# A change to a kernel

A Trainium2 kernel in raw Bass. Each change is traced through the code before it is run; then its result is given, and at the end why.

## The inputs

From the reference program:

~~~python
D_MODEL = 1024
BATCH = 1
SEQ = 2048
DEPTH = 1
DEC_BATCH = 8
DEC_SEQ = 8
PAST_LEN = 8192
PAGE_SIZE = 128
N_HEADS = 8
N_KV_HEADS = 2
HEAD_DIM = 64
GQA_GROUP = N_HEADS // N_KV_HEADS
N_IDX_HEADS = 8
D_IDX = 64
TOPK_MAX = 256
HGRN_HEADS = 4
HGRN_DK = 128
HGRN_DV = 128
HGRN_CHUNK = 64
NUM_BUCKETS = 32
MAX_EXACT = 16
MAX_DISTANCE = 128
ATTN_WIDTH = N_HEADS * HEAD_DIM
HGRN_WIDTH = HGRN_HEADS * HGRN_DV
MIX_WIDTH = ATTN_WIDTH + HGRN_WIDTH
D_FF = 4 * D_MODEL
QUERY_BLOCK = 128
EPS = 1e-6
kernel_name = "hymba_dsa_hgrn2_sandwich_step"
_drawn_inputs = setup_inputs
def setup_inputs(seed: int = 0) -> dict:
    key = jax.random.key(seed)
    ks = jax.random.split(key, 24)
    n_pages = PAST_LEN // PAGE_SIZE
    used = DEC_BATCH * n_pages
    n_phys = used + max(1, used // 4)
    proj = sum(_split_sizes())
    def nrm(k, shape, scale=1.0):
        return jax.random.normal(k, shape, dtype=jnp.float32) * scale
    def gain(k, shape):
        return 1.0 + nrm(k, shape, 0.02)
    page_table = jax.random.permutation(ks[0], n_phys)[:used].reshape(DEC_BATCH, n_pages).astype(jnp.int32)
    return {
        "x_prompt": nrm(ks[1], (BATCH, SEQ, D_MODEL)),
        "x_sample": nrm(ks[2], (DEC_BATCH, DEC_SEQ, D_MODEL)),
        "cache_k": nrm(ks[3], (DEPTH, n_phys, PAGE_SIZE, N_KV_HEADS, HEAD_DIM)),
        "cache_v": nrm(ks[4], (DEPTH, n_phys, PAGE_SIZE, N_KV_HEADS, HEAD_DIM)),
        "cache_idx_k": nrm(ks[5], (DEPTH, n_phys, PAGE_SIZE, D_IDX)),
        "state_hgrn": nrm(ks[6], (DEPTH, DEC_BATCH, HGRN_HEADS, HGRN_DK, HGRN_DV), 0.5),
        "page_table": page_table,
        "rel_bias": nrm(ks[7], (NUM_BUCKETS, N_HEADS), 0.5),
        "hgrn_lb_logits": nrm(ks[8], (DEPTH + 1, HGRN_HEADS * HGRN_DK)),
        "norm_pre_mix": gain(ks[9], (DEPTH, D_MODEL)),
        "norm_post_mix": gain(ks[10], (DEPTH, D_MODEL)),
        "norm_pre_mlp": gain(ks[11], (DEPTH, D_MODEL)),
        "norm_post_mlp": gain(ks[12], (DEPTH, D_MODEL)),
        "w_in": nrm(ks[13], (DEPTH, D_MODEL, proj), D_MODEL ** -0.5),
        "w_out": nrm(ks[14], (DEPTH, MIX_WIDTH, D_MODEL), MIX_WIDTH ** -0.5),
        "hgrn_out_norm": gain(ks[15], (DEPTH, HGRN_WIDTH)),
        "w_up": nrm(ks[16], (DEPTH, D_MODEL, D_FF), D_MODEL ** -0.5),
        "w_down": nrm(ks[17], (DEPTH, D_FF, D_MODEL), D_FF ** -0.5),
    }
def setup_inputs(seed=0):
    import zlib
    import numpy as np
    out = dict(_drawn_inputs(seed))
    spreads = {}
    factors = {'norm_post_mix': 10.737,
     'norm_pre_mlp': 37.81,
     'norm_post_mlp': 61.421,
     'hgrn_out_norm': 10.901,
     'rel_bias': 3.639,
     'cache_k': 3.232}
    for name, (base, spread) in spreads.items():
        noise = np.random.default_rng([zlib.crc32(name.encode()), seed]).standard_normal(out[name].shape)
        drawn = base * np.exp(spread * noise) if base else spread * noise
        out[name] = __import__('jax').numpy.asarray(drawn.astype(out[name].dtype))
    for name, factor in factors.items():
        out[name] = (out[name] * factor).astype(out[name].dtype)
    return out
~~~

## The kernel

This version passes the check below. Parts that the changes do not touch are left out, as marked.

~~~python
import math
from contextlib import ExitStack
import numpy as np
import concourse.bass as bass
from concourse import mybir
F32 = mybir.dt.float32
F32R = mybir.dt.float32r
BF16 = mybir.dt.bfloat16
I32 = mybir.dt.int32
ALU = mybir.AluOpType
ACT = mybir.ActivationFunctionType
AX = mybir.AxisListType
D = 1024
T = 2048
NS, TS = 8, 8
TA = T + NS * TS
P = 128
KD = D // P
HEADS, KVH, DH = 8, 2, 64
GROUP = HEADS // KVH
IH, DI = 8, 64
RH, DK = 4, 128
FF = 4 * D
PAST, PAGE = 8192, 128
# ... lines 25 to 27 left out
BUCKETS, MAX_EXACT, MAX_DIST = 32, 16, 128
C_Q, C_K, C_V, C_QI, C_KI, C_WI, C_RQ, C_RF, C_RI, C_RG, PROJ = np.cumsum(
# ... lines 30 to 33 left out
SKEW = 3 * P
LEVELS = 7
LEAST_K = 1e-37
ST = 512
NST = T // ST
class Chain:
    def __init__(self, eng, sem, base=0):
        self.eng, self.sem, self.base, self.n = eng, sem, base, 0
# ... lines 42 to 45 left out
def memory(nc, ctx):
    def sb(name, shape, dt=F32):
        return ctx.enter_context(nc.sbuf_tensor(name, shape, dt))
    def ps(name, shape, dt=F32):
        return ctx.enter_context(nc.psum_tensor(name, shape, dt))
    def sem(name):
        return nc.alloc_semaphore(name)
    return sb, ps, sem
# ... lines 54 to 56 left out
def projections(nc, io, sc, head):
    RAW = 3
# ... lines 59 to 67 left out
    with ExitStack() as ctx:
        sb, ps, sem = memory(nc, ctx)
# ... lines 70 to 73 left out
        ident = sb("identA", [P, P])
# ... lines 75 to 102 left out
        h_rdy, turned, h_hi, h_lo = sem("a_h"), sem("a_hTps"), sem("a_hThi"), sem("a_hTlo")
        sq_s, rs_s, rs_s_in, hs_rdy, turned_s, hs_hi, hs_lo = (sem(f"a_s_{n}") for n in ("sq", "rs", "rsin", "h", "ps", "hi", "lo"))
# ... lines 105 to 129 left out
        def wait_unit(eng, i, kind, n):
            if n < 3:
                eng.wait_ge(u_done, 3 * (NK * i + KINDS.index(kind)) + n + 1)
            else:
                eng.wait_ge(w_used, unit(i, kind, 3) + 1)
        def wait_sample(eng, kind):
            eng.wait_ge(s_done, KINDS.index(kind) + 1)
        def flat(a):
            return a.rearrange("p c t -> p (c t)")
        with nc.Block() as block:
            @block.sync
            def _(sp):
                cols = io["w_in"][0].rearrange("(k p) c -> p k c", p=P)
                def load(g):
# ... lines 144 to 155 left out
                    else:
                        c0 = {"rq": C_RQ, "rf": C_RF, "qi": C_QI, "ri": C_RI, "rg": C_RG}[kind]
                        sp.dma_start(raw[:, b, :].rearrange("p (k c) -> p k c", k=2), cols[:, own, c0:c0 + ST]).then_inc(w_in[b], 16)
# ... lines 159 to 226 left out
                sp.dma_start(ident[:, :], io["ident"]).then_inc(ident_in, 16)
# ... lines 228 to 258 left out
            def _(pool):
                pool.dma_start(xs[:, :], io["x_sample"].rearrange("b t (o d) -> (b t) o d", o=1)[:, 0, :]).then_inc(xs_in, 16)
                for i in range(1, NST):
                    pool.wait_ge(turned, KD * i)
# ... lines 263 to 284 left out
            def _(act):
# ... lines 286 to 306 left out
                def turned_high(i, k, b):
                    act.wait_ge(turned, KD * i + k + 1)
# ... lines 309 to 336 left out
                def sample(p):
                    def turned_rows(kind):
                        act.wait_ge(sT_ps, KINDS.index(kind) + 1)
# ... lines 340 to 344 left out
                    if p == 9:
                        act.wait_ge(sT_ps, KINDS.index("rg") + 1)
# ... lines 347 to 427 left out
            def _(dve):
# ... lines 429 to 459 left out
                def leave(i, kind, n):
                    wait_unit(dve, i, kind, n)
                    z = acc[:, bank(i, kind, n), :]
                    if kind == "kv":
# ... lines 464 to 466 left out
                        dve.sem_inc(kv_rdy, 1)
# ... lines 468 to 503 left out
                def sample(p):
                    if p == 4:
                        dve.wait_ge(sT_ps, 1)
                        keys_values(kvst_s, acc[0:SR, bank_s("kv"), :])
                        dve.sem_inc(kv_s_rdy, 1)
# ... lines 509 to 547 left out
                dve.sem_inc(lb_exp, 1)
# ... lines 549 to 601 left out
            def _(pe):
# ... lines 603 to 608 left out
                def turn(i, k, b):
                    for t in range(4):
                        mm = pe.transpose(acc[:, b, t * P:(t + 1) * P], xt[:, t, k * P:(k + 1) * P], ident[:, :])
                    mm.then_inc(turned, 1)
# ... lines 613 to 643 left out
                for t in range(4):
                    pe.wait_ge(h_rdy, t + 1)
                    for k in range(KD):
                        mm = pe.transpose(acc[:, k, t * P:(t + 1) * P], xt[:, t, k * P:(k + 1) * P], ident[:, :])
                        if t == 3:
                            mm.then_inc(turned, 1)
                for i in range(NST):
                    h = aT[:, i % 2, :, :, :]
                    for p in range(PER):
# ... lines 653 to 684 left out
                        if p in (5, 6):
                            c0 = 0 if p == 5 else 256
# ... lines 687 to 699 left out
                        if i == END - 1 and p == 18:
                            pe.wait_ge(hs_rdy, 1)
                            for k in range(KD):
                                pe.transpose(acc[:, 7, k * SR:(k + 1) * SR], xs[:, k * P:(k + 1) * P], ident[0:SR, 0:SR]).then_inc(turned_s, 1)
# ... lines 704 to 715 left out
def recurrence_prompt(nc, io, sc, gidx, gkv, ahead, head):
# ... lines 717 to 721 left out
    with ExitStack() as ctx:
        sb, ps, sem = memory(nc, ctx)
        qt, kt, bt, bk, vt, gt = (head[n] for n in ("r_q", "r_k", "r_b", "b_less_log_k", "r_v", "r_g"))
        ident, joined, second = (head[n] for n in ("identR", "level_mask_joined", "level_masks_second"))
# ... lines 726 to 734 left out
        S = sb("state", [P, RH, P])
# ... lines 736 to 738 left out
        lv = ps("levels", [P, 4, RH * P])
        pT, pO, pS = ps("kd_T", [P, RH * P]), ps("o", [P, 2, RH * P]), ps("s_new", [P, RH * P])
# ... lines 741 to 772 left out
        with nc.Block() as block:
            @block.sync
            def _(sp):
                def turned(dst, src, g, par, done):
                    sp.dma_start(dst[:, par, :, :], sc[src][:, :, bass.ds(g * P, P)].rearrange("h p t -> p h t")).then_inc(done[par], 16)
                def load_k(g, par):
                    turned(kt, "rkT", g, par, k_in)
                def load_b(g, par):
                    turned(bk, "rbkT", g, par, b_in)
                    turned(bt, "rbT", g, par, b_in)
                def load_qv(g, par):
                    turned(qt, "rqT", g, par, qv_in)
# ... lines 785 to 789 left out
                def store(g, par):
                    sp.wait_ge(mix_rdy, RH * g + RH)
                    sp.sem_inc(spare, 1)
                    sp.dma_start(sc["mix"][bass.ds(g * P, P), 512:1024],
                                 mx[:, par, :, :].rearrange("p h v -> p (h v)")).then_inc(mix_out[par], 16)
                for par in range(2):
                    sp.sem_inc(k_in[par], 16)
                    sp.sem_inc(b_in[par], 32)
                    sp.sem_inc(qv_in[par], 32)
                    sp.sem_inc(gate_rdy[par], 16)
                def index_inputs(r2):
                    if r2 == 0:
                        for dst, n in (("identX", "ident"), ("same_query", "same_query"), ("unseen", "unseen_new")):
# ... lines 803 to 805 left out
                    wsrc = sc["wi"][T:TA, :].rearrange("(j q) h -> h q j", q=TS)
                    for h in range(IH):
# ... lines 808 to 812 left out
                def next_inputs(g, par, before=None):
                    sp.wait_ge(lv_done, SLOTS * g + 1)
                    sp.sem_inc(spare, 1)
                    load_k(g + 2, par)
                    sp.wait_ge(exp_done, LEVELS * g + LEVELS)
                    sp.sem_inc(spare, 1)
# ... lines 819 to 823 left out
                    sp.sem_inc(spare, 1)
# ... lines 825 to 843 left out
            def _(pool):
                def body(g, j, par):
                    pool.wait_ge(b_in[par], 32 * j + 32)
                    pool.sem_inc(spare, 1)
                    for n in range(1, LEVELS):
# ... lines 849 to 854 left out
                        _, bs, ref = halves(flat(bt[:, par, :, :]), l)
# ... lines 856 to 870 left out
            def _(act):
# ... lines 872 to 887 left out
                def body(g, j, par):
                    first = isinstance(g, int) and g == 0
                    def decayed(h):
                        return act.activation(kd[:, h, :], bk[:, par, h, :], ACT.Exp, bias=bt[:, par, h, P - 1:P], scale=-1.0)
# ... lines 892 to 894 left out
                    act.activation(eb[:, par, :, :], bt[:, par, :, :], ACT.Exp).then_inc(eb_done, 1)
# ... lines 896 to 899 left out
                    for h in range(RH):
                        act.activation(X[:, ORDER[0], h * P:h * P + H], bk[:, par, h, 0:H], ACT.Exp, bias=bt[:, par, h, H - 1:H], scale=-1.0)
                        i = act.activation(X[:, ORDER[0], h * P + H:(h + 1) * P], bt[:, par, h, H:P], ACT.Exp, bias=mid[:, par, h:h + 1])
# ... lines 903 to 926 left out
            def _(dve):
# ... lines 928 to 930 left out
                dve.sem_inc(mix_out[1], 16)
# ... lines 932 to 941 left out
                def root_one(g):
                    dve.wait_ge(rs_done, 3 * g + 3)
                    dve.sem_inc(spare, 1)
                    dve.tensor_tensor(st[:, 2, :], st[:, 2, :], st[:, 1, :], ALU.mult).then_inc(vy_rdy, 1)
                def root_two(g):
                    dve.wait_ge(vy_rdy, g + 1)
                    dve.sem_inc(spare, 1)
                    dve.scalar_tensor_tensor(st[:, 3, :], st[:, 2, :], -3.0, st[:, 3, :], ALU.add, ALU.mult).then_inc(root_rdy, 1)
                def mix(g, j, par):
# ... lines 951 to 953 left out
                    dve.sem_inc(spare, 1)
# ... lines 955 to 957 left out
                def middle(g, j, par):
                    dve.wait_ge(b_in[par], 32 * j + 32)
                    dve.tensor_scalar(mid[:, par, :], bt[:, par, :, P // 2 - 1], -1.0, None, ALU.mult).then_inc(mid_rdy, 1)
                def body(g, j, par):
                    first = isinstance(g, int) and g == 0
                    q = qt[:, par, :, :]
                    def pick(slot):
                        dve.wait_ge(lv_done, SLOTS * g + slot + 1)
                        dve.wait_ge(cp_done, SLOTS * g + slot)
                        dve.sem_inc(spare, 1)
# ... lines 968 to 1020 left out
            def _(pe):
                def body(g, j, par):
# ... lines 1023 to 1040 left out
                    for slot in range(1, SLOTS):
# ... lines 1042 to 1047 left out
                        if slot == 3:
                            pe.wait_ge(kd_rdy, g + 1)
                            pe.wait_ge(kdn_rdy, g)
                            for h in range(RH):
                                kdt = pe.transpose(pT[:, h * P:(h + 1) * P], kd[:, h, :], ident[:, :])
# ... lines 1053 to 1068 left out
NT = T // P
FIRST = TOPK // P
SEARCHED = list(range(FIRST, NT))
NSRCH = len(SEARCHED)
# ... lines 1073 to 1075 left out
def split_search():
    cost, mine = {"dve": 4400.0, "act": 5500.0}, {"dve": [], "act": []}
    for i in sorted(SEARCHED, key=lambda i: -WIDTH[i]):
# ... lines 1079 to 1081 left out
        mine[who].append(i)
# ... lines 1083 to 1090 left out
HEAD_BYTES = 4 * sum(math.prod(shape[1:]) for _, shape, _ in HEAD_TILES)
def attention(nc, io, sc, head):
    with ExitStack() as ctx:
        sb, _, _ = memory(nc, ctx)
# ... lines 1095 to 1098 left out
        with ExitStack() as place:
            at = memory(nc, place)[0]
            at("ahead_skip", [P, SOFF[NT] + NEWC + 2 * T + 4 * IH * P + NT * IH + 3 * P + 64])
# ... lines 1102 to 1105 left out
        with ExitStack() as place:
# ... lines 1107 to 1109 left out
            entry = {"near": probs[:, 1, 1, :].rearrange("p (h w) -> p h w", h=HEADS),
                     "q": probs[:, 1, 2, 0:HEADS * P].rearrange("p (h t) -> p h t", h=HEADS),
                     "k": probs[:, 1, 2, HEADS * P:].rearrange("p (n t) -> p n t", n=KVH),
                     "v": probs[:, 1, 3, :].rearrange("p (i n d) -> p i n d", i=NT, n=KVH),
                     "ident": at("identP", [P, P])[:, :], "fold": at("foldP", [P, DH])[:, :]}
        own_semaphores(nc, recurrence_prompt, io, sc, gidx, gkv, ahead, head)
        with ExitStack() as pctx:
            score = memory(nc, pctx)[0]("score", [P, SOFF[NT]])
            with ExitStack() as sctx:
                sb = memory(nc, sctx)[0]
                score_s = sb("scoreS", [P, NEWC])
                first = {n: sb(n, shape, dt) for n, shape, dt in (
                    ("kiT", [P, T], F32), ("ki_high", [P, T], F32R), ("qi_rows", [P, 2, IH, P], F32), ("qi_parts", [P, 2, IH, P], F32R),
                    ("wi", [P, NT, IH], F32), ("later", [P, P], I32), ("bits", [P, 32], I32), ("bits_negated", [P, 32], I32),
                    ("fold", [P, P], F32), ("fold_twice", [P, P], F32))}
                own_semaphores(nc, index_sample, io, sc, score_s, gidx, first, ahead)
                own_semaphores(nc, score_prompt_and_search_sample, io, sc, score, score_s, keep, first)
                own_semaphores(nc, mark_sample, io, score_s, bad_s, keep)
            own_semaphores(nc, attend_sample_and_search_prompt, io, sc, bad_s, gkv, score, keep)
            own_semaphores(nc, mark_prompt_and_recur_sample, io, sc, score, keep, entry)
        own_semaphores(nc, attend_prompt, io, sc, probs, entry)
def load_index_queries(eng, sc, qr, n, done):
    i, b = SEARCHED[n], n % 2
    for half in range(2):
        src = sc["qiT"][:, 64 * half:64 * half + 64, i * P:(i + 1) * P].rearrange("b p t -> p b t")
        for r in range(0, P, 64):
            eng.dma_start(qr[r:r + 64, b, half:IH:2, :], src).then_inc(done, 16)
# ... lines 1137 to 1152 stand in the diff
        q_hi, q_lo = sem("i_q_hi"), sem("i_q_lo")
        rb, rb31 = sb("rel_bias", [BUCKETS, HEADS]), sb("rel_bias_far", [BUCKETS, HEADS])
        rbw = sb("rel_bias_wide", [BUCKETS, HEADS, P])
# ... lines 1156 to 1162 stand in the diff
        cd, ca, sel_s = (sb(n, [P, 1]) for n in ("count_dve_s", "count_act_s", "keeps_s"))
        cand_s, ncand_s, kept_s = (sb(n, [P, 1], I32) for n in ("candidate_s", "minus_candidate_s", "kept_s"))
        cf_s, ncf_s = cand_s[:, :].bitcast(F32), ncand_s[:, :].bitcast(F32)
        cand_rdy, as_cnt, ds_cnt, folded, chain_s = (sem("i_s_" + n) for n in ("cand", "act", "dve", "folded", "chain"))
        ROUNDS, FOLD, UPDATE = 32, 5, 3
        units_wide = np.cumsum([0] + [w + 250 for i, c, w, h in UNITS])
        count_at = {r: int(np.searchsorted(units_wide, units_wide[-1] * r // ROUNDS, "right")) - 1 for r in range(ROUNDS)}
        for r in range(1, ROUNDS):
            count_at[r] = max(count_at[r], count_at[r - 1] + UPDATE + 1)
        assert count_at[ROUNDS - 1] < len(UNITS)
# ... lines 1173 to 1181 stand in the diff
                for n in range(2, NSRCH):
                    if n >= 4:
                        sp.wait_ge(q_lo, n - 3)
                    load_index_queries(sp, sc, qr, n, q_rdy[n % 2])
                sp.wait_ge(bt_rdy, HEADS)
                sp.dma_start(sc["skew"].rearrange("h p w -> p h w"), skew[:, :, :]).then_inc(sk_out, 16)
# ... lines 1188 to 1193 stand in the diff
                    pool.wait_ge(dots_done, tile_end[n - 2])
                    if n > 2:
                        pool.wait_ge(q_lo, n - 2)
                    pool.tensor_copy(qs[:, b, :, :], qr[:, b, :, :]).then_inc(q_hi, 1)
# ... lines 1198 to 1203 stand in the diff
                def fold_counts(r):
                    pe.wait_ge(as_cnt, r + 1)
# ... lines 1206 to 1217 stand in the diff
                        w = min(ST, wide - c)
                        k = slice(c0 + c, c0 + c + w)
# ... lines 1220 to 1229 stand in the diff
            def _(act):
                def count(r):
                    act.wait_ge(cand_rdy, r + 1)
                    act.wait_ge(as_cnt, r)
                    act.activation(ja_s[:, :], score_s[:, ND_S:NEWC], ACT.Sign, bias=ncf_s[:, 0:1], accum_out=ca[:, 0:1])\
                        .then_inc(as_cnt, 1)
                for u, (i, c0, wide, h) in enumerate(UNITS):
# ... lines 1237 to 1242 stand in the diff
            @block.vector
            def _(dve):
                link = Chain(dve, chain_s)
                def count(r):
                    dve.wait_ge(ds_cnt, r)
                    dve.tensor_scalar(jd_s[:, :], score_s[:, 0:ND_S], cf_s[:, 0:1], None, ALU.is_ge, ALU.add,
                                      accum_out=cd[:, 0:1]).then_inc(ds_cnt, 1)
                def update(r):
                    dve.wait_ge(folded, r + 1)
                    if r == 0:
                        link(dve.tensor_scalar(sel_s[:, :], pc, LEAST_S, None, ALU.is_ge))
                        link(dve.tensor_scalar(F_s[:, :], sel_s[:, :], -1.0, None, ALU.add))
                        link(dve.tensor_scalar(flip_s[:, :], sel_s[:, :], 2.0, -1.0, ALU.mult, ALU.add))
                    else:
                        link(dve.tensor_scalar(kept_s[:, :], pc, LEAST_S, None, ALU.is_ge))
# ... lines 1258 to 1260 left out
                    dve.sem_inc(cand_rdy, 1)
                link(dve.memset(cand_s[:, :], 0))
                link(dve.memset(ncand_s[:, :], 0))
                dve.sem_inc(cand_rdy, 1)
                dve.memset(sent[:, :], SENT).then_inc(z_rdy, 1)
                dve.wait_ge(z_rdy, 1)
                for u, (i, c0, wide, h) in enumerate(UNITS):
                    if u == min(head_at) - 8:
                        dve.wait_ge(b_const, 48)
                        dve.tensor_tensor(rb[:, :], rb31[:, :], rb[:, :], ALU.subtract).then_inc(b_wide, 1)
                        dve.wait_ge(b_wide, 1)
                        dve.tensor_copy(rbw[:, :, :], rb[:, :].rearrange("b (h o) -> b h o", o=1).to_broadcast([BUCKETS, HEADS, P]))\
                            .then_inc(b_wide, 1)
# ... lines 1274 to 1285 stand in the diff
                    if u in round_of:
# ... lines 1287 to 1293 stand in the diff
def mark_prompt_and_recur_sample(nc, io, sc, score, keep, entry):
    LV = 3
    DT, AT_ = split_search()
    nd, columns = search_columns(DT, AT_)
    ACTS = slice(nd, nd + len(AT_))
    col = {i: n for n, i in enumerate(columns)}
    with ExitStack() as ctx:
        sb, ps, sem = memory(nc, ctx)
        F, flip = keep["F"], keep["flip"]
        Ff = F[:, :].bitcast(F32)
        jd = sb("junk_above", [P, T], BF16)
# ... lines 1305 to 1318 left out
        ident, lmask, ind = sb("identS", [P, P]), sb("level_masksS", [P, LEVELS + 1, P], I32), sb("seq_of", [NQ, NS])
# ... lines 1320 to 1324 left out
        lv, pK, pO, pR = ps("s_lv", [P, LV + 1, ST]), ps("s_pK", [NQ, ST]), ps("s_pO", [P, ST]), ps("s_pR", [NQ, ST])
# ... lines 1326 to 1332 left out
        TILES = SEARCHED[1:] + SEARCHED[:1]
        with nc.Block() as block:
            @block.sync
            def _(sp):
# ... lines 1337 to 1341 left out
                sp.dma_start(ident[:, :], io["ident"]).then_inc(ld, 16)
# ... lines 1343 to 1350 left out
                sp.dma_start(entry["near"], bass.AP(sc["skew"].tensor, P - 1, [[SKEW - 1, P], [P * SKEW, HEADS], [1, 2 * P]])).then_inc(entry_in, 16)
                sp.dma_start(entry["v"].rearrange("p i n d -> p i (n d)"), io["v_prompt"].rearrange("(i p) d -> p i d", p=P)).then_inc(entry_in, 16)
                sp.dma_start(entry["ident"], io["ident"]).then_inc(entry_in, 16)
# ... lines 1354 to 1356 left out
                for n, i in enumerate(TILES):
# ... lines 1358 to 1375 left out
            def _(act):
                def recurrence():
# ... lines 1378 to 1396 left out
                    act.sem_inc(a_st, 1)
# ... lines 1398 to 1414 left out
                for n, i in enumerate(TILES):
# ... lines 1416 to 1427 left out
            def _(dve):
# ... lines 1429 to 1435 left out
                def recurrence():
# ... lines 1437 to 1482 left out
                    dve.sem_inc(d_st, 99 - link.n)
# ... lines 1484 to 1493 left out
                for n, i in enumerate(AT_):
# ... lines 1495 to 1502 left out
                dve.sem_inc(F_rdy, 1)
# ... lines 1504 to 1508 left out
                dve.sem_inc(early_rdy, 1)
                for n, i in enumerate(TILES):
# ... lines 1511 to 1524 left out
            def _(pe):
                pe.wait_ge(ld, LOADED)
                pe.wait_ge(d_st, 12)
                for h in range(RH):
# ... lines 1529 to 1532 left out
                    mm = pe.transpose(pK[:, h * P:(h + 1) * P], kd[:, h, :], ident[:, :])
# ... lines 1534 to 1544 left out
                for h in range(RH):
                    mm = pe.transpose(pR[:, h * P:(h + 1) * P], oT[:, h * NQ:(h + 1) * NQ], ident[:, :])
# ... lines 1547 to 1555 left out
FPAIRS = FF // P // 2
def attend_prompt(nc, io, sc, E, entry):
    PAIRS = [(i, n) for i in range(NT) for n in range(KVH)]
    UNITS = [(i, GROUP * n + g) for i, n in PAIRS for g in range(GROUP)]
    with ExitStack() as ctx:
        sb, ps, sem = memory(nc, ctx)
        kT, kh = sb("kT", [P, KVH, T]), sb("k_high", [P, KVH, T], F32R)
        VS = sb("v_parts", [P, NT, KVH, 2, DH], F32R)
        qr, qs = sb("q_rows", [P, 2, HEADS, P]), sb("q_parts", [P, 2, HEADS, P], F32R)
        identr = sb("ident_rounded", [P, P], F32R)
        bias = sb("bias_parts", [P, 2, HEADS, 2 * P], F32R)
        near, V, k_first, ident, fold = (entry[n] for n in ("near", "v", "k", "ident", "fold"))
# ... lines 1568 to 1571 left out
        nmx, rs, rec = (sb(n, [P, 2, HEADS]) for n in ("minus_max", "row_sum", "one_over_sum"))
        om = sb("attn_rows", [P, 2, HEADS, DH])
        bad = sb("bad", [P, 2, T], BF16)
        lg = ps("minus_logits", [P, 3, ST])
        pT = ps("p_T", [P, 3, ST])
        pO = ps("attn", [P, 2, ST])
        k_rdy = sem("p_k")
        K_PIECES = (slice(0, ST), slice(ST, T))
# ... lines 1580 to 1585 left out
        k_hi, k_lo, q_hi, q_lo, v_hi, v_lo = (sem("p_" + n) for n in ("k_hi", "k_lo", "q_hi", "q_lo", "v_hi", "v_lo"))
# ... lines 1587 to 1590 left out
        steps = [(p, k) for p, (i, n) in enumerate(PAIRS) for k in range(i + 1)]
        first_step = np.cumsum([0] + [i + 1 for i, n in PAIRS]).tolist()
        chunks = [(u, c) for u, (i, h) in enumerate(UNITS) for c in range(0, WIDTH[i], ST)]
        first_chunk = [n for n, (u, c) in enumerate(chunks) if u % GROUP == 0 and c == 0] + [len(chunks)]
# ... lines 1595 to 1602 left out
        unit_end = [n + 1 for n, (u, c) in enumerate(chunks) if c + ST >= WIDTH[UNITS[u][0]]]
        ended = {first_step[p + 1] + 1: p for p in range(len(PAIRS))}
        turn_at, back_at = [], []
        for s in range(len(steps) + 4):
            if s < len(steps):
                turn_at.append(len(turn_at) + len(back_at))
            if s - 2 in ended:
                back_at.append(len(turn_at) + len(back_at))
        def freed(slot):
            if slot in turn_at:
                return "turned", turn_at.index(slot) + 1
            return "folded", back_at.index(slot) + 1
        def q_raw(i):
            return qr[:, i % 2, :, :] if i else entry["q"]
        with nc.Block() as block:
            @block.sync
            def _(sp):
                for i in range(NT):
# ... lines 1621 to 1625 left out
                    if i >= 2:
                        sp.wait_ge(q_lo, i - 1)
                        sp.wait_ge(m_rdy, unit_end[HEADS * (i - 1) - 1])
# ... lines 1629 to 1644 left out
            def _(pool):
# ... lines 1646 to 1688 left out
                for i in range(NT):
                    b = i % 2
                    pool.wait_ge(q_hi, i + 1)
                    pool.tensor_tensor(qs[64:P, b, :, :], q_raw(i)[64:P, :, :], qs[64:P, b, :, :].bitcast(F32),
                                       ALU.subtract).then_inc(q_lo, 1)
# ... lines 1694 to 1696 left out
                    pool.wait_ge(q_lo, i + 1)
                    for c in range(sum(WITH_TILE[:i]), sum(WITH_TILE[:i + 1])):
# ... lines 1699 to 1702 left out
            def _(pe):
# ... lines 1704 to 1706 left out
                def logits(n):
                    u, c = chunks[n]
                    i, h = UNITS[u]
                    if h == 0 and c == 0:
                        pe.wait_ge(q_lo, i + 1)
# ... lines 1712 to 1777 left out
            def _(act):
                def q_high(i):
                    if i:
                        act.wait_ge(q_rdy[i % 2], 64 * ((i + 1) // 2))
                    if i >= 2:
                        act.wait_ge(lg_done, unit_end[HEADS * (i - 1) - 1])
# ... lines 1784 to 1813 left out
                act.activation(identr[:, :], ident, ACT.Copy).then_inc(b_hi, 1)
                act.activation(bias[:, 0, :, :], near, ACT.Copy).then_inc(b_hi, 1)
# ... lines 1816 to 1835 left out
            def _(dve):
# ... lines 1837 to 1843 left out
                dve.tensor_tensor(bias[:, 1, :, :], near, bias[:, 0, :, :].bitcast(F32), ALU.subtract).then_inc(b_lo, 1)
                dve.wait_ge(b_lo, 1)
                def masked(n):
# ... lines 1847 to 1859 left out
                    if n + 1 == unit_end[u] and i >= 2:
                        dve.wait_ge(p_rdy, u - 2 * HEADS + 1)
# ... lines 1862 to 1904 left out
NQ = NS * TS
# ... lines 1906 to 1912 left out
def index_sample(nc, io, sc, score, gidx, first, ahead):
    NG, NB = 64, 3
    with ExitStack() as ctx:
        sb, ps, sem = memory(nc, ctx)
        ident, qb, wd, e2, W, kn, unseen, G = (ahead[n] for n in (
# ... lines 1918 to 1926 left out
        q_hi, q_lo, w_rdy, w_hi, w_lo = (sem("x_" + n) for n in ("qh", "ql", "w", "wh", "wl"))
# ... lines 1928 to 1930 left out
        keys_hi, keys_lo, prompt_q_hi, prompt_q_lo = (sem("x_p_" + n) for n in ("k_hi", "k_lo", "q_hi", "q_lo"))
        HT = T // 2
        SPLIT_K, SPLIT_Q = (24, 28), (36, 40)
        with nc.Block() as block:
            @block.sync
            def _(sp):
# ... lines 1937 to 1941 left out
                sp.dma_start(first["wi"][:, :, :], sc["wi"][0:T, :].rearrange("(i p) h -> p i h", p=P)).then_inc(const_in, 16)
# ... lines 1943 to 1954 left out
            def _(pe):
# ... lines 1956 to 1963 left out
                def dots(n):
                    if n == 0:
                        pe.wait_ge(q_lo, 1)
# ... lines 1967 to 2031 left out
            def _(dve):
# ... lines 2033 to 2039 left out
                for n in range(NG + 5):
                    if n == 2:
                        dve.wait_ge(q_hi, 1)
                        dve.tensor_tensor(q2[:, 1, :, :], qb[:, :, :], q2[:, 0, :, :].bitcast(F32), ALU.subtract).then_inc(q_lo, 1)
# ... lines 2044 to 2079 left out
def mark_sample(nc, io, score, bad, keep):
    NX, Y = NR // 2, 4
    NG = NX // Y
    with ExitStack() as ctx:
        sb, ps, sem = memory(nc, ctx)
# ... lines 2085 to 2087 left out
        before, own = sb("y_before", [P, NG, P]), sb("y_own", [P, 2, Y * P])
        total, upto, base, zero = (sb(n, [P, P]) for n in ("y_total", "y_upto", "y_base", "y_zero"))
# ... lines 2090 to 2095 left out
        pc, pp = ps("y_pc", [P, ST]), ps("y_pp", [P, 4, ST])
# ... lines 2097 to 2102 left out
        with nc.Block() as block:
# ... lines 2104 to 2108 left out
            def _(pe):
                pe.wait_ge(ld, 32)
                for n in range(2):
                    pe.wait_ge(d_cnt, n + 1)
                    pe.matmul(pc[:, 0:1], fold[:, :], cd[:, :], start=True, stop=True).then_inc(folded, 1)
# ... lines 2114 to 2128 left out
            def _(dve):
# ... lines 2130 to 2139 left out
                dve.sem_inc(F_rdy, 1)
# ... lines 2141 to 2176 left out
def attend_sample_and_search_prompt(nc, io, sc, bad, gkv, score, keep):
    RC = 16
    NCK = NR // 4
    KB, VB, TB = 4, 4, 4
    NPAIR = NS // 2
    LASTP = NCK // 4
    with ExitStack() as ctx:
        sb, ps, sem = memory(nc, ctx)
        ident = sb("identZ", [P, P])
# ... lines 2186 to 2189 left out
        K, V = sb("k_rows", [P, KB, RC * P]), sb("v_rowsS", [P, VB, RC * P])
        turned = sb("turned", [P, TB, ST])
        L = sb("logitsS", [P, PAST + TS])
# ... lines 2193 to 2235 left out
        with nc.Block() as block:
            @block.sync
            def _(sp):
                for dst, n in ((thr, "least_count"), (biti, "bits"), (bitn, "bits_negated")):
                    sp.dma_start(dst[:, :], io[n]).then_inc(search_rdy, 16)
                sp.dma_start(ident[:, :], io["ident"]).then_inc(id_rdy, 16)
# ... lines 2242 to 2249 left out
                for h in range(HEADS):
                    for r in (0, HQ):
                        sp.dma_start(bn[r + h * TS:r + (h + 1) * TS, :], bass.AP(sc["skew"].tensor, h * P * SKEW + P - 1,
                                                                                 [[SKEW - 1, TS], [1, P + TS]])).then_inc(new_rdy, 16)
# ... lines 2254 to 2259 left out
                sp.wait_ge(out, 16 * HEADS * NS)
# ... lines 2261 to 2287 left out
            def _(pe):
# ... lines 2289 to 2347 left out
                def turn_new(pair):
                    e = ev_n(pair)
                    bank_free(e)
                    pe.transpose(tz[0:TS, e % TB, 0:P], L[:, PAST:PAST + TS], ident[:, :]).then_inc(t_done, 1)
# ... lines 2352 to 2359 left out
                for phase in range(NPAIR + 1):
                    scores, weighs = phase < NPAIR, phase > 0
                    for x in range(NCK + 1):
                        for s in range(2):
                            if scores and x < NCK:
                                turn_k(phase, x, s)
                            if scores and x:
                                if phase == 0 and x == 1 and s == 0:
                                    pe.wait_ge(q_rdy, 16 * HEADS)
# ... lines 2369 to 2373 left out
                        if scores and x == NCK // 2:
                            if phase == 0:
                                pe.wait_ge(new_rdy, 16 * (2 + 2 * HEADS))
# ... lines 2377 to 2386 left out
            def _(act):
# ... lines 2388 to 2403 left out
                def copy(e, rows=P, w=ST):
# ... lines 2405 to 2407 left out
                    act.activation(turned[0:rows, e % TB, 0:w], tz[0:rows, e % TB, 0:w], ACT.Copy).then_inc(t_rdy, 1)
# ... lines 2409 to 2433 left out
            def _(dve):
                link, link_c = Chain(dve, chain), Chain(dve, chain_c)
                def update(r, g):
# ... lines 2437 to 2448 left out
                    if r < ROUNDS - 1:
                        link_c(dve.tensor_tensor(cand[:, c], F[:, c], biti[:, r:r + 1].to_broadcast([P, c.stop - c.start]), ALU.bitwise_xor))
                        dve.sem_inc(cand_rdy[g], 1)
                def rounds():
                    dve.wait_ge(search_rdy, 48)
                    link_c(dve.memset(cand[:, :], 0))
                    for g in range(2):
                        dve.sem_inc(cand_rdy[g], 1)
# ... lines 2457 to 2481 left out
                def finish(pair):
                    dve.wait_ge(o_done, pair + 1)
                    if pair:
                        dve.wait_ge(out, 32 * HEADS * pair)
# ... lines 2486 to 2493 left out
                for phase in range(NPAIR + 1):
# ... lines 2495 to 2504 left out
                    if phase < NPAIR:
                        dve.wait_ge(l_rdy, NCK * (phase + 1))
                        near = L[:, 0:PAST].rearrange("a (r p) -> a r p", p=P)[:, :, P - 2:P]
                        if phase == 0:
                            dve.wait_ge(new_rdy, 16 * (2 + 2 * HEADS))
# ... lines 2510 to 2522 left out
HALVES, QUADS = 2, KD // 2
ORDER_OF_PRODUCTS = ("P1", "P2", "P6", "P5", "P7", "P3", "P4")
NPROD = len(ORDER_OF_PRODUCTS)
# ... lines 2526 to 2536 left out
def output_and_mlp(nc, io, sc):
    TILES = NT + 1
    LOAD = 3
    SAMPLE = 0
    RAW, SLOTS, AHEAD, UP_BANKS = 12, NPROD, 5, 8
    UNITS = [(h, f) for h in range(HALVES) for f in range(FPAIRS)]
# ... lines 2543 to 2549 left out
    READY_AT = [n + 1 for n, piece in enumerate(PIECES) if piece[0] == "w"]
# ... lines 2551 to 2563 left out
    with ExitStack() as ctx:
        _, _, sem = memory(nc, ctx)
# ... lines 2566 to 2568 left out
        with ExitStack() as world:
            sb, ps, _ = memory(nc, world)
# ... lines 2571 to 2579 left out
            gain, ident, st = sb("gain_pre_mlp", [P, KD]), sb("identO", [P, P]), sb("stats_out", [P, 4, 2 * TILES])
            acc, tm, th = ps("out_acc", [P, 2, 2, ST]), ps("mix_turned", [P, 2 * ST]), ps("rows_turned", [P, 2 * ST])
        with ExitStack() as world:
            sb, ps, _ = memory(nc, world)
# ... lines 2584 to 2592 left out
        with ExitStack() as world:
            sb, ps, _ = memory(nc, world)
# ... lines 2595 to 2631 left out
        xs_hi, xs_lo, sz_rdy, z_turned, srelu_rdy, shid_rdy, hs_hi, hs_lo = (
            sem("d_s_" + n) for n in ("x_hi", "x_lo", "z", "turned", "relu", "hid", "h_hi", "h_lo"))
# ... lines 2634 to 2674 left out
        def adds(s):
# ... lines 2676 to 2703 left out
        with nc.Block() as block:
            @block.sync
            def _(sp):
# ... lines 2707 to 2752 left out
                sp.dma_start(ident[:, :], io["ident"]).then_inc(ident_in, 16)
# ... lines 2754 to 2775 left out
                for u in range(NU):
                    for i in range(NPROD):
                        upto = READY_AT[min(NPROD * u + i, len(READY_AT) - 1)] + RAW
# ... lines 2779 to 2890 left out
            def _(act):
# ... lines 2892 to 2983 left out
                def after(s, k):
                    for row in normed(s):
                        if row == "sample":
                            act.wait_ge(s_rows, 2)
                        else:
                            act.wait_ge(by_dve, adds(s))
# ... lines 2990 to 3072 left out
            def _(dve):
# ... lines 3074 to 3169 left out
                def out_of_bank(s):
# ... lines 3171 to 3176 left out
                    dve.wait_ge(by_dve, adds(s - ROWS_OF))
# ... lines 3178 to 3181 left out
                    elif i == P7:
                        dve.tensor_tensor(c22, c22, z, ALU.add).then_inc(by_dve, 1)
                        dve.wait_ge(by_dve, adds(s) - 1)
# ... lines 3185 to 3187 left out
                    elif i == P1:
                        dve.tensor_tensor(c11, c11, z, ALU.add).then_inc(by_dve, 1)
                        dve.wait_ge(by_dve, adds(s) - 3)
# ... lines 3191 to 3465 left out
def constants():
# ... lines 3467 to 3479 left out
    wide = lambda a: np.ascontiguousarray(np.broadcast_to(a, (P, len(a))))
# ... lines 3481 to 3508 left out
    io = dict(io)
# ... lines 3510 to 3515 left out
    io = views(io)
# ... lines 3517 to 3530 left out
    io = {n: nc.dram_tensor("in_" + n, a.shape, mybir.dt.from_np(a.dtype), kind="ExternalInput").ap() for n, a in arrays.items()}
    for n, shape in _OUTS:
        io[n] = nc.dram_tensor("out_" + n, shape, F32, kind="ExternalOutput").ap()
# ... lines 3534 to 3538 left out
~~~

## The check

Each version is built for the chip and then run in the instruction-level simulator with its race detector on. The run must end, and the outputs must be finite and agree with the reference within bounds. A version can fail by a data race, a semaphore race, a deadlock, NaN or inf, wrong values, a read of memory that it has not written, or a refusal by the build. The simulator fills memory that was never written with NaN and refuses most reads of bytes that still belong to an earlier tile. The race detector takes semaphore waits and drains, with what follows from them, as order. Queue order serves between TensorE's matmuls and transposes, except in the row-tile case below; on another engine it does not order a compute instruction's write after an earlier compute instruction's read, whatever the distance. It also counts as data races, when nothing orders them, two engines on one PSUM bank and 32-partition quadrant, reads included; two matmuls from different row tiles of one tiling mode into one bank and quadrant; and two Pool instructions in which different Q7 cores both read or both write the same 16 partitions, the cores being counted from each operand's start partition. A wait on an engine's compute instruction covers its earlier compute instructions. Most reads of SBUF or PSUM bytes last written under another tensor's name are refused, padding included.

## Change 1, to the kernel above

~~~diff
--- before.py
+++ after.py
@@ -1137,16 +1137,20 @@
 def score_prompt_and_search_sample(nc, io, sc, score, score_s, keep, first):
     UNITS = [(i, c, w, h) for i in SEARCHED for c, w in ([(0, WIDTH[i])] if WIDTH[i] <= 2 * ST else [(0, 2 * ST), (2 * ST, WIDTH[i] - 2 * ST)])
              for h in range(IH)]
+    ON_PE = 3
     tile_end = [n + 1 for n, (i, c, w, h) in enumerate(UNITS) if (h, c + w) == (IH - 1, WIDTH[i])]
     with ExitStack() as ctx:
         sb, ps, sem = memory(nc, ctx)
         kiT, kh, qr, qs, wi = (first[n] for n in ("kiT", "ki_high", "qi_rows", "qi_parts", "wi"))
-        RB, DB = 3, 3
+        RB, DB = 4, 3
+        LAG = 2
         R = sb("relu", [P, RB, 2 * ST])
         sent = sb("sentinel", [P, P])
         later = first["later"]
         dots = ps("dots", [P, DB, 2 * ST])
-        pc, bt = ps("folded_counts", [P, ST])[:, 0:1], ps("bias_turned", [P, ST])[:, 0:SKEW]
+        pc, part = ps("folded_counts", [P, ST])[:, 0:1], ps("first_heads", [P, ST])
+        ident, spread = sb("identI", [P, P]), sb("wi_spread", [P, 2, ON_PE, P])
+        id_in, spread_rdy, part_done = sem("i_ident"), sem("i_spread"), sem("i_part")
         z_rdy = sem("i_zero")
         q_rdy = [sem(f"i_q{b}") for b in range(2)]
         dots_done, relu_done, acc_done = sem("i_dots"), sem("i_relu"), sem("i_acc")
@@ -1156,7 +1160,10 @@
         boh = sb("bucket_of", [BUCKETS, SKEW])
         skew = sb("minus_bias", [P, HEADS, SKEW])
         b_const, b_wide, bt_ps, bt_rdy, sk_out = (sem("i_b_" + n) for n in ("const", "wide", "ps", "rdy", "out"))
-        head_at = {24 + 14 * h: h for h in range(HEADS)}
+        narrow = [u for u, (i, c, w, h) in enumerate(UNITS) if w <= ST and i >= 8 and h in (0, 2, 4)]
+        head_at = {u: h for h, u in enumerate(narrow[:HEADS])}
+        def bt(h):
+            return dots[:, narrow[h] % DB, ST:ST + SKEW]
         F_s, flip_s = keep["F_s"], keep["flip_s"]
         jd_s, ja_s = sb("junk_dve_s", [P, ND_S], BF16), sb("junk_act_s", [P, NA_S], BF16)
         fold, fold2, biti, bitn = (first[n] for n in ("fold", "fold_twice", "bits", "bits_negated"))
@@ -1173,9 +1180,12 @@
         round_of = {u: r for r, u in count_at.items()}
         LATE_FOLD = [r for r, u in count_at.items() if u + FOLD >= len(UNITS)]
         LATE_UPDATE = [r for r, u in count_at.items() if u + UPDATE >= len(UNITS)]
+        def on_pe(upto):
+            return sum(1 for i, c, w, h in UNITS[:max(upto, 0)] if h < ON_PE)
         with nc.Block() as block:
             @block.sync
             def _(sp):
+                sp.dma_start(ident[:, :], io["ident"]).then_inc(id_in, 16)
                 sp.dma_start(rb[:, :], io["rel_bias"]).then_inc(b_const, 16)
                 sp.dma_start(rb31[:, :], io["rel_bias"][BUCKETS - 1:BUCKETS, :].to_broadcast([BUCKETS, HEADS])).then_inc(b_const, 16)
                 sp.dma_start(boh[:, :], io["bucket_of"]).then_inc(b_const, 16)
@@ -1188,6 +1198,15 @@
                 sp.wait_ge(sk_out, 16)
             @block.gpsimd
             def _(pool):
+                def spread_weights(n):
+                    if n >= 2:
+                        pool.wait_ge(q_lo, n - 1)
+                        pool.wait_ge(part_done, on_pe(tile_end[n - 2]))
+                    for h in range(ON_PE):
+                        pool.tensor_scalar(spread[:, n % 2, h, :], ident[:, :], wi[:, SEARCHED[n], h:h + 1], None, ALU.mult).then_inc(spread_rdy, 1)
+                pool.wait_ge(id_in, 16)
+                spread_weights(0)
+                spread_weights(1)
                 for n in range(2, NSRCH):
                     b = n % 2
                     pool.wait_ge(q_rdy[b], 64 * (n // 2))
@@ -1198,6 +1217,7 @@
                     pool.wait_ge(q_hi, n - 1)
                     pool.tensor_tensor(qs[64:P, b, :, :], qr[64:P, b, :, :], qs[64:P, b, :, :].bitcast(F32),
                                        ALU.subtract).then_inc(q_lo, 1)
+                    spread_weights(n)
                 pool.wait_ge(q_lo, NSRCH - 2)
             @block.tensor
             def _(pe):
@@ -1206,12 +1226,26 @@
                     pe.wait_ge(ds_cnt, r + 1)
                     pe.matmul(pc, fold2[:, :], cd[:, :], start=True, stop=False)
                     pe.matmul(pc, fold[:, :], ca[:, :], start=False, stop=True).then_inc(folded, 1)
+                def add_on_pe(u):
+                    i, c0, wide, h = UNITS[u]
+                    if h >= ON_PE:
+                        return
+                    n, w = SEARCHED.index(i), min(ST, wide)
+                    pe.wait_ge(relu_done, u + 1)
+                    if h == 0:
+                        pe.wait_ge(spread_rdy, ON_PE * (n + 1))
+                        if u:
+                            pe.wait_ge(acc_done, u - IH + ON_PE + 1)
+                    pe.matmul(part[:, 0:w], spread[:, n % 2, h, :], R[:, u % RB, 0:w], start=(h == 0), stop=(h == ON_PE - 1)).then_inc(part_done, 1)
                 for u, (i, c0, wide, h) in enumerate(UNITS):
                     b = SEARCHED.index(i) % 2
                     if h == 0 and c0 == 0 and SEARCHED.index(i) >= 2:
                         pe.wait_ge(q_lo, SEARCHED.index(i) - 1)
                     if u >= DB:
                         pe.wait_ge(relu_done, u - DB + 1)
+                    turned = sum(1 for v in head_at if v < u)
+                    if wide > ST and turned:
+                        pe.wait_ge(bt_rdy, turned)
                     if u - FOLD in round_of:
                         fold_counts(round_of[u - FOLD])
                     for c in range(0, wide, ST):
@@ -1220,10 +1254,12 @@
                         pe.matmul(dots[:, u % DB, c:c + w], qs[:, b, h, :], kh[:, k], start=True, stop=False)
                         mm = pe.matmul(dots[:, u % DB, c:c + w], qs[:, b, h, :], kiT[:, k].bitcast(F32R), start=False, stop=True)
                     mm.then_inc(dots_done, 1)
+                    if u >= LAG:
+                        add_on_pe(u - LAG)
                     if u in head_at:
                         pe.wait_ge(b_wide, 2)
-                        pe.wait_ge(bt_rdy, head_at[u])
-                        pe.matmul(bt, rbw[:, head_at[u], :], boh[:, :], start=True, stop=True).then_inc(bt_ps, 1)
+                        pe.wait_ge(bt_rdy, sum(1 for v in head_at if v <= u - 2 * DB))
+                        pe.matmul(bt(head_at[u]), rbw[:, head_at[u], :], boh[:, :], start=True, stop=True).then_inc(bt_ps, 1)
                 for r in LATE_FOLD:
                     fold_counts(r)
             @block.scalar
@@ -1237,6 +1273,7 @@
                     act.wait_ge(dots_done, u + 1)
                     if u >= RB:
                         act.wait_ge(acc_done, u - RB + 1)
+                        act.wait_ge(part_done, on_pe(u - RB + 1))
                     act.activation(R[:, u % RB, 0:wide], dots[:, u % DB, 0:wide], ACT.Relu).then_inc(relu_done, 1)
                     if u in round_of:
                         count(round_of[u])
@@ -1274,12 +1311,24 @@
                     if u - UPDATE in round_of:
                         update(round_of[u - UPDATE])
                     s, r = score[:, SOFF[i] + c0:SOFF[i] + c0 + wide], R[:, u % RB, 0:wide]
+                    near, far = slice(0, min(ST, wide)), slice(ST, wide)
+                    w = wi[:, i, h:h + 1]
                     dve.wait_ge(relu_done, u + 1)
-                    if h == 0:
-                        dve.tensor_scalar(s, r, wi[:, i, h:h + 1], None, ALU.mult).then_inc(acc_done, 1)
+                    dve.wait_ge(acc_done, u)
+                    if h < ON_PE and wide <= ST:
+                        dve.sem_inc(acc_done, 1)
+                    elif h == 0:
+                        dve.tensor_scalar(s[:, far], r[:, far], w, None, ALU.mult).then_inc(acc_done, 1)
+                    elif h < ON_PE:
+                        dve.scalar_tensor_tensor(s[:, far], r[:, far], w, s[:, far], ALU.mult, ALU.add).then_inc(acc_done, 1)
+                    elif h == ON_PE:
+                        dve.wait_ge(part_done, on_pe(u))
+                        adds = [dve.scalar_tensor_tensor(s[:, near], r[:, near], w, part[:, near], ALU.mult, ALU.add)]
+                        if wide > ST:
+                            adds.append(dve.scalar_tensor_tensor(s[:, far], r[:, far], w, s[:, far], ALU.mult, ALU.add))
+                        adds[-1].then_inc(acc_done, 1)
                     else:
-                        dve.wait_ge(acc_done, u)
-                        dve.scalar_tensor_tensor(s, r, wi[:, i, h:h + 1], s, ALU.mult, ALU.add).then_inc(acc_done, 1)
+                        dve.scalar_tensor_tensor(s, r, w, s, ALU.mult, ALU.add).then_inc(acc_done, 1)
                     if (h, c0 + wide) == (IH - 1, WIDTH[i]):
                         dve.wait_ge(acc_done, u + 1)
                         dve.copy_predicated(score[:, SOFF[i + 1] - P:SOFF[i + 1]], later[:, :], sent[:, :]).then_inc(z_rdy, 1)
@@ -1287,7 +1336,7 @@
                         count(round_of[u])
                     if u - 1 in head_at:
                         dve.wait_ge(bt_ps, head_at[u - 1] + 1)
-                        dve.tensor_copy(skew[:, head_at[u - 1], :], bt).then_inc(bt_rdy, 1)
+                        dve.tensor_copy(skew[:, head_at[u - 1], :], bt(head_at[u - 1])).then_inc(bt_rdy, 1)
                 for r in LATE_UPDATE:
                     update(r)
                 dve.wait_ge(z_rdy, 1 + NSRCH)
~~~

### Trace

**1. Hunks in order.**
- H1: `ON_PE = 3`, `RB` 3 to 4, `LAG = 2`; PSUM `bias_turned` replaced by `part` [P, 512]; SBUF `ident`, `spread` [P, 2, 3, P]; semaphores `id_in`, `spread_rdy`, `part_done`.
- H2: `head_at` now from `narrow`; `bt(h)` is `dots[:, narrow[h] % 3, 512:896]`.
- H3: `on_pe`; SP loads `ident`.
- H4, H5: Pool writes `spread` in `spread_weights`, for n = 0, 1 and after each split.
- H6: `add_on_pe` (reads `spread`, `R`, writes `part`); PE wait on `bt_rdy` before wide units.
- H7: call at lag 2; bias matmul into `bt(h)` with a new `bt_rdy` count.
- H8: ACT waits on `part_done`.
- H9: DVE accumulation split into near and far.
- H10: DVE copy reads `bt(h)`.

**2. Units.** The line for `WIDTH` is left out. The sentinel slice `SOFF[i + 1] - P:SOFF[i + 1]` and `steps` over `range(i + 1)` point to `WIDTH[i] = 128(i+1)`, with `SEARCHED` = 2..15. Tiles 2 to 7 have 8 units each, u = 0..47. From tile 8 there are 16: eight of width 1024, then eight of width `WIDTH - 1024`. Tile 8: 48..63, second width 128. Tile 9: 64..79, 256. Tile 10: 80..95, 384. Tile 11: 96..111, 512. Total 176. `narrow` = 56, 58, 60, 72, 74, 76, 88, 90, 92, ...; eight heads take the first eight. `narrow % 3` = 2, 1, 0, 0, 2, 1, 1, 0. The rb preparation sits at u = 48.

**3. Space.** PSUM: `dots` 3 × 4 KiB = 6 banks, plus `folded_counts` and `first_heads`, 8 banks as before. SBUF grows by 4096 + 512 + 3072 = 7680 bytes per partition; the total cannot be formed from the printed lines.

**4. `spread`.** `wi` and `ident` are fp32 in SBUF, legal for Pool; both start at partition 0. `pool.wait_ge(id_in, 16)` covers `ident`. Each call writes three disjoint slices. Is slot n % 2 overwritten while PE reads it? For n = 2 the wait is `part_done >= on_pe(tile_end[0])` = on_pe(8) = 3, reached by add_on_pe(2) in iteration 4. For n = 8 (tile 10) tile_end[6] = 64 gives 24, both chunks of tile 8. PE waits `spread_rdy >= 3(n+1)` at h == 0. For n = 2: Pool first waits `dots_done >= 8`, PE needs `q_lo >= 1` at u = 16 and `spread_rdy >= 9` in iteration 18. No cycle forms. The three writes of slot 0 from n = 0 are behind `part_done`, which follows `spread_rdy`.

**5. `part`.** add_on_pe(u) at h = 0 waits `acc_done >= u - 8 + 3 + 1`. For u = 8 that is 4, the increment of unit 3, the DVE reader of `part`. Every group has 8 units, so the offset holds. The `start=True` matmul opens the group in its own bank. DVE at u = 3 waits `part_done >= on_pe(3)` = 3; at u = 11, 6. The increment on `adds[-1]` covers the earlier near add. The last on-PE unit is 170, issued in iteration 172 < 176, so none is dropped. Both operands are fp32 and w ≤ 512.

**6. Progress with RB = 4.** Iteration 4 issues dots(4), which needs `relu_done >= 2`, then add_on_pe(2), which needs `relu_done >= 3`. relu(4) needs `acc_done >= 1` and `part_done >= on_pe(1)` = 1, given in iteration 2. relu(6) needs on_pe(3) = 3. For `part`, DVE unit 3 waits for iteration 4 only. `fold_counts(r)` at count + 5 needs `ds_cnt` from DVE unit count, which needs at most iteration count + 1. Nothing waits in a ring. R slot reuse is closed by the two ACT waits.

**7. `dve.sem_inc(acc_done, 1)`.** It follows `wait_ge(acc_done, u)`, so all earlier increments have landed and the count stays in order. In those units DVE does not touch `R`.

**8. Values.** `spread[:, b, h, :]` is diagonal with `wi`, so `part` = Σ over h < 3 of w_h·relu_h on the near columns. Unit h = 3 writes `s[near]` = r·w + part, with one PSUM input. Far columns start at h = 0 and add through h = 3. The sums are complete.

**9. `bt` writes against ACT.** Unit u = 56 uses slot 2. Dots and relu(56) touch columns 0:128, the first bank. `bt(0)` is columns 512:896, the second bank. Its last reader was relu(53), wide, and dots(56) already waited `relu_done >= 54`. Closed for every head unit the same way.

**10. Second-bank reuse by wide dots.** u = 64 waits `bt_rdy >= 3`, u = 80 waits 6, u = 96 waits 8. The copies at DVE units 57, 59, 61 need only earlier PE iterations. ACT's wide reads follow `dots_done`, hence those copies. Bias on bias: u = 72 (slot 0, last used at 60) waits for the count of v ≤ 66, which is 3; u = 88 waits 6; u = 90 (slot 0, from 72) waits 6. Within a trio the slots differ. Relu(57), (59) and the other narrow units stay in first banks while DVE reads second banks.

**11. `bt_ps` and `bt_rdy` counting.** Both rise once per head in order, each from one engine. PE at 58 waits `bt_rdy >= 0`; the DVE copy waits `bt_ps >= h + 1`. SP waits 8 before storing `skew`. Sound.

**12. DVE neighbours.** The copy_predicated at tile end writes the last 128 columns after `acc_done >= u + 1`. The next unit, h = 0, writes another tile's far columns or nothing. In unit h = 3, near and far are disjoint, and the far read of `s` is behind `acc_done >= u`. Does DVE read `part` while PE writes its bank? The next write waits on step 5's count. The `pc` bank is unchanged.

**13. Folds against updates.** `update(r)` at count + 3 waits `folded`, which PE gives at iteration count + 5, before dots(count + 5). That iteration needs `relu_done >= count + 3`, that is relu(count + 2), needing `acc_done >= count - 1`. An earlier add_on_pe(count + 2) in iteration count + 4 with h = 0 needs `acc_done >= count - 2`, and relu(count + 2). All precede DVE unit count + 3. A wide-unit wait on `bt_rdy` precedes the fold: at u = 64, a count of 59 would block DVE in unit 62, after the copy at 61. At u = 80 and 96 the copies at 77 and 91 would precede blocks at 78 and 94. The Pool chain for `spread_rdy` needs only earlier PE work. ACT's `count(r)` waits `cand_rdy` from update(r − 1) at its count + 3, with counts at least 4 apart; the fold at previous count + 5 needs relu(previous + 2), issued earlier. The `b_wide` wait at 56 is met at DVE unit 48. No deadlock.

**14. First reads.** `R[:, u % 4, 0:w]` is written by relu(u) before PE reads it; `part[near]` is written over the same w. `wi` comes from the previous phase under the same name.

**15. Weighing.** No certain fault appears. The riskiest new access is the bias matmul into the second bank of a `dots` slot; `pe.wait_ge(relu_done, u - DB + 1)` closes it against ACT, and `pe.wait_ge(bt_rdy, turned)` closes the later wide overwrite. The tightest progress point is the copy at 61 and 77, one unit ahead of a possible block. The SBUF growth of 7680 bytes remains unsummed. The forecast is a pass.

Verdict before the run: it passes the check (chance of passing: 72 in 100).

### Result

The version passed the check. It also gave the right result on a Trainium2 chip.

## Why change 1 passed

A near version failed with a data race:

~~~text
PsumBankConflict: PSUM bank conflict (core 0): PE WRITE(counts_and_bias) and the earlier DVE READ(counts_and_bias) both use PSUM bank 6, partitions 0-31, and nothing orders them: the earlier instruction is DVE instruction #1073 and engine PE is only synchronized with DVE instructions through #1071.
[cut]
~~~

From that version to this one:

~~~diff
--- before.py
+++ after.py
@@ -1149,6 +1149,5 @@
         later = first["later"]
         dots = ps("dots", [P, DB, 2 * ST])
-        small, part = ps("counts_and_bias", [P, ST]), ps("first_heads", [P, ST])
-        pc, bt = small[:, SKEW:SKEW + 1], small[:, 0:SKEW]
+        pc, part = ps("folded_counts", [P, ST])[:, 0:1], ps("first_heads", [P, ST])
         ident, spread = sb("identI", [P, P]), sb("wi_spread", [P, 2, ON_PE, P])
         id_in, spread_rdy, part_done = sem("i_ident"), sem("i_spread"), sem("i_part")
@@ -1162,5 +1161,8 @@
         skew = sb("minus_bias", [P, HEADS, SKEW])
         b_const, b_wide, bt_ps, bt_rdy, sk_out = (sem("i_b_" + n) for n in ("const", "wide", "ps", "rdy", "out"))
-        head_at = {24 + 14 * h: h for h in range(HEADS)}
+        narrow = [u for u, (i, c, w, h) in enumerate(UNITS) if w <= ST and i >= 8 and h in (0, 2, 4)]
+        head_at = {u: h for h, u in enumerate(narrow[:HEADS])}
+        def bt(h):
+            return dots[:, narrow[h] % DB, ST:ST + SKEW]
         F_s, flip_s = keep["F_s"], keep["flip_s"]
         jd_s, ja_s = sb("junk_dve_s", [P, ND_S], BF16), sb("junk_act_s", [P, NA_S], BF16)
@@ -1242,4 +1244,7 @@
                     if u >= DB:
                         pe.wait_ge(relu_done, u - DB + 1)
+                    turned = sum(1 for v in head_at if v < u)
+                    if wide > ST and turned:
+                        pe.wait_ge(bt_rdy, turned)
                     if u - FOLD in round_of:
                         fold_counts(round_of[u - FOLD])
@@ -1254,6 +1259,6 @@
                     if u in head_at:
                         pe.wait_ge(b_wide, 2)
-                        pe.wait_ge(bt_rdy, head_at[u])
-                        pe.matmul(bt, rbw[:, head_at[u], :], boh[:, :], start=True, stop=True).then_inc(bt_ps, 1)
+                        pe.wait_ge(bt_rdy, sum(1 for v in head_at if v <= u - 2 * DB))
+                        pe.matmul(bt(head_at[u]), rbw[:, head_at[u], :], boh[:, :], start=True, stop=True).then_inc(bt_ps, 1)
                 for r in LATE_FOLD:
                     fold_counts(r)
@@ -1332,5 +1337,5 @@
                     if u - 1 in head_at:
                         dve.wait_ge(bt_ps, head_at[u - 1] + 1)
-                        dve.tensor_copy(skew[:, head_at[u - 1], :], bt).then_inc(bt_rdy, 1)
+                        dve.tensor_copy(skew[:, head_at[u - 1], :], bt(head_at[u - 1])).then_inc(bt_rdy, 1)
                 for r in LATE_UPDATE:
                     update(r)
~~~

All 8 PSUM banks are taken: `dots` has 6, `folded_counts` and `first_heads` one each. `part` therefore displaces `bt`. The deciding rule comes from the message and from the Trainium skill, "PSUM — Partial Sum Buffer": two engines on one bank and quadrant need an order, even on disjoint columns.

The near version put `pc` (`small[:, SKEW:SKEW + 1]`) and `bt` (`small[:, 0:SKEW]`) into `counts_and_bias`, bank 6. Each wait guarded one use only: `ds_cnt` for `pc`, `bt_rdy` for `bt`. The message does not name the pair. It is likely either a fold matmul against the `skew` copy or the bias matmul against an `update` read of `pc`. That version on a chip: not run.

Here `pc` has its own bank. A fold waits on `ds_cnt`, raised by a `count` that follows the previous `update` on VectorE.

`bt(h)` is `dots[:, narrow[h] % DB, ST:ST + SKEW]`, the second bank of a slot whose unit has `w <= ST`. The VectorE copy follows the bias matmul by `dve.wait_ge(bt_ps, head_at[u - 1] + 1)`. Three waits order the TensorE writes to that bank after earlier reads:
- `pe.wait_ge(relu_done, u - DB + 1)` covers the earlier wide ScalarE read.
- `pe.wait_ge(bt_rdy, turned)` holds wide dots until the copies finish.
- The count `v <= u - 2 * DB` orders one bias write after the copy of the previous one in that slot.

The trace in hindsight. Steps 9 and 10 decided it: head units 56, 58, 60, 72, 74, 76, 88, 90 use slots 2, 1, 0, 0, 2, 1, 1, 0, and the `bt_rdy` waits 3, 6, 8 at u = 64, 80, 96 recount correctly. All unit numbers rest on step 2's inferred `WIDTH`, whose line is left out. Step 12 closed `pc` with "The `pc` bank is unchanged" and did not name the `ds_cnt` wait that orders it. The build settles step 3's open doubt: the added 7680 bytes of SBUF fit.

To carry over. When a new PSUM tile forces an existing one to share a bank, list every TensorE write and every ScalarE or VectorE access of that bank, whatever the columns, and find a wait for each pair. The waits that guarded each use separately need not cover the cross pairs.
